# A change to a kernel

A Trainium2 kernel in raw Bass. Each change is traced through the code before it is run; then its result is given, and at the end why.

## The inputs

From the reference program:

~~~python
D_MODEL = 1024
BATCH = 1
SEQ = 256
DEPTH = 4
N_MIXERS = 3
BLOCK = 128
ROPE_THETA = 10000.0
NORM_EPS = 1e-6
A_HEADS = 8
A_HEAD_DIM = D_MODEL // (2 * A_HEADS)
A_V_DIM = 2 * A_HEAD_DIM
A_IN = 4 * A_HEADS * A_HEAD_DIM + A_HEADS * A_V_DIM
B_HEADS = 16
B_HEAD_DIM = D_MODEL // B_HEADS
B_IN = 3 * B_HEADS * B_HEAD_DIM
C_HEADS = 16
C_KV_HEADS = 2
C_GROUP = C_HEADS // C_KV_HEADS
C_HEAD_DIM = 64
WINDOW = 128
C_IN = (C_HEADS + 2 * C_KV_HEADS) * C_HEAD_DIM
ROPE_DIM = 64
FFN_HIDDEN = -(-8 * D_MODEL // (3 * 256)) * 256
N_A = (DEPTH + 2) // 3
N_B = (DEPTH + 1) // 3
N_C = DEPTH // 3
DEPTH_2 = 1
PLE_DIM = 256
HEAD_DIM = 64
ATTN_WIDTH = D_MODEL // 2
ATTN_HEADS = ATTN_WIDTH // HEAD_DIM
SSM_WIDTH = D_MODEL - ATTN_WIDTH
SSM_GROUP = 16
SSM_GROUPS = SSM_WIDTH // SSM_GROUP
SSM_STATE = 64
MIX_WIDTH = ATTN_WIDTH + SSM_WIDTH
IN_WIDTH = 4 * ATTN_WIDTH + 2 * SSM_WIDTH
DILATED_CONFIGS = ((128, 1), (512, 4), (2048, 16))
BLOCK_Q = 128
EPS = 1e-6
DT_MIN = 1e-3
def setup_inputs(seed=0):
    out = dict(first_inputs(seed))
    for name, value in second_inputs(seed + 1).items():
        if name != "x":
            out[name + "_2"] = value
    return out
def setup_inputs(seed=0):
    import zlib
    import numpy as np
    out = dict(_drawn_inputs(seed))
    spreads = {}
    factors = {'c_sinks': 3.933,
     'mix_norm_2': 8.0,
     'q_norm_2': 8.0,
     'k_norm_2': 8.0,
     'lambda_re_2': 64.0,
     'lambda_im_2': 64.0,
     'log_dt_2': 64.0,
     'b_re_2': 64.0,
     'b_im_2': 64.0,
     'c_re_2': 64.0,
     'c_im_2': 64.0,
     'w_glu_2': 4.431,
     'b_glu_2': 64.0,
     'ple_norm_2': 64.0,
     'p_2': 2.914,
     'w_ple_gate_2': 4.347,
     'w_ple_proj_2': 2.92}
    for name, (base, spread) in spreads.items():
        noise = np.random.default_rng([zlib.crc32(name.encode()), seed]).standard_normal(out[name].shape)
        drawn = base * np.exp(spread * noise) if base else spread * noise
        out[name] = __import__('jax').numpy.asarray(drawn.astype(out[name].dtype))
    for name, factor in factors.items():
        out[name] = (out[name] * factor).astype(out[name].dtype)
    return out
~~~

## The kernel

This version passes the check below. Parts that the changes do not touch are left out, as marked.

~~~python
import math
from contextlib import ExitStack
import numpy as np
import concourse.bass as bass
from concourse import mybir
F32 = mybir.dt.float32
F32R = mybir.dt.float32r
I32 = mybir.dt.int32
ALU = mybir.AluOpType
ACT = mybir.ActivationFunctionType
AX = mybir.AxisListType.X
P = 128
TOK = 256
M = TOK // P
D = 1024
KT = D // P
HALF = 32
HD = 64
# ... lines 19 to 22 left out
RING = 3
UNIT = 2048
DEPTH = 4
SSM_COL = 512
CH = 16
TILES = 16
# ... lines 29 to 74 left out
D_GROUPS = (("q", 0), ("k", 0), ("q", 2), ("k", 2), ("q", 4), ("q", 6), ("k", 4), ("k", 6))
# ... lines 76 to 86 left out
PROJ, OUT_A, GLU, OUT_S = L_UNITS, L_UNITS + 1, L_UNITS + 3, L_UNITS + 4
RAW_UNITS = 4
C_ACC = {(0, 0): 0, (0, 1): 7, (1, 0): 1, (1, 1): 2}
def col_units(cols):
    out = []
    for c in range(0, cols, 512):
        n = min(512, cols - c)
        kt = UNIT // n
        out.append([(c, n, k, kt) for k in range(0, KT, kt)])
    return out
def in_chunks(kind):
    if kind == "window":
        return [[(c, 256, 0, KT)] for c in (1024, 0, 256, 512, 768)]
    chunks = col_units(MIXER[kind]["cols"])
    return [chunks[c] for c in D_ORDER]
def out_chunks():
    first, second = col_units(D)
    return [[first[0], second[0]], [first[1], second[1]]]
G_ROWS = 4 * DEPTH + 2
MIX_ROW, PLE_ROW = 4 * DEPTH, 4 * DEPTH + 1
# ... lines 107 to 113 stand in the diff
        for _ in range(NCH - 1):
            out += gate_up + [(None, 0, 4)]
# ... lines 116 to 121 left out
def build(nc, a, out, layers=DEPTH):
    ctx = ExitStack()
    with ctx:
        def sb(name, shape, dt=F32):
            return ctx.enter_context(nc.sbuf_tensor(name, shape, dt))
        def sem(name):
            return ctx.enter_context(nc.semaphore(name))
# ... lines 129 to 132 left out
        tok = sb("tok", [P, M, D])
        xt_head = sb("xt_head", [P, KT, TOK], F32R)
        xt_rest = sb("xt_rest", [P, KT, TOK], F32R)
# ... lines 136 to 141 left out
        scr_v = sb("scr_v", [P, 2, 512])
# ... lines 143 to 183 left out
        gain_t = sb("gain_t", [P, KT, G_ROWS])
        rstd_post = sb("rstd_post", [P, M])
        rcp_l = sb("rcp_l", [P, 2, 4])
        PAR = 2 * TILES + 4 + 4 + 2
        s5_par_t = sb("s5_par_t", [P, PAR])
# ... lines 189 to 198 left out
        gain_rows = scr_a[0:MIX_ROW, :]
# ... lines 200 to 230 left out
        ps = ctx.enter_context(nc.psum_tensor("ps", [P, 8, 512], F32))
# ... lines 232 to 241 left out
        const_in = sem("const_in")
        ident_in = sem("ident_in")
        masks_in = sem("masks_in")
# ... lines 245 to 251 stand in the diff
        head_done = sem("head_done")
        rest_done = sem("rest_done")
        unit_used = sem("unit_used")
        evac_v = sem("evac_v")
        rope_made = sem("rope_made")
        rope_added = sem("rope_added")
# ... lines 258 to 263 left out
        gain_rows_in = sem("gain_rows_in")
        gain_turned = sem("gain_turned")
        late_rows_in = sem("late_rows_in")
        late_turned = sem("late_turned")
        late_there = sem("late_there")
# ... lines 269 to 272 left out
        xt_ready = sem("xt_ready")
        xt_head_done = sem("xt_head_done")
        xt_rest_done = sem("xt_rest_done")
# ... lines 276 to 290 left out
        trig_done = sem("trig_done")
# ... lines 292 to 346 left out
        OUT_UNITS = sum(len(c) for c in col_units(D))
        FFN_UNITS = 3 * NCH
        TOTAL = sum(units_of(k) + OUT_UNITS + FFN_UNITS for k in layer_names) + units_of("dilated") + 1 + OUT_UNITS + 1 + OUT_UNITS
# ... lines 350 to 354 left out
        FIRST_GATE = TOTAL - OUT_UNITS
# ... lines 356 to 366 left out
        def quarters(u):
            return 4 * u if u <= FIRST_RAW else 4 * (u - RAW_UNITS)
        TURNS = sum({"diff": 8, "stick": len(B_TURNS), "window": 5}[k] for k in layer_names) + 9
        GLU_AT = ((4, 0), (5, 0), (7, 0), (7, TOK))
# ... lines 371 to 376 stand in the diff
            return [tiles2(t_[:, 512 * half:512 * half + 512]) for t_ in tabs[g]]
        GATE_TURNS = ((0, 0), (1, 0), (0, 1), (1, 1))
        def raw(u):
# ... lines 380 to 385 stand in the diff
            return [(slice(n * t, n * t + n), gain_t[:, k0 + t, row:row + 1], 1 if n == 512 else t % 2) for t in range(kt)]
        def acc_bank(kind, m, c):
            return {"diff": 2 + 2 * m + c, "stick": 2 + m + 2 * c, "window": C_ACC[m, c]}[kind]
# ... lines 389 to 398 left out
        def diff_turned(i):
            what, first = D_GROUPS[i]
# ... lines 401 to 429 left out
        def cols_of(c):
            return slice(512 * c, 512 * c + 512)
# ... lines 432 to 441 left out
        @block.sync
# ... lines 443 to 450 stand in the diff
                elif u == FIRST_GATE + RING:
                    sp.wait_ge(unit_used, FIRST_GATE - RING + 1)
                elif u >= RING and raw_unit(u - RING):
                    sp.wait_ge(unit_used, u - RING + 1)
# ... lines 455 to 461 stand in the diff
                s = kmaj(w)[:, k:k + kt, c:c + n]
                load(u, 0, v[:, 0:kt // 2, :], s[:, 0:kt // 2, :], v[:, kt // 2:kt, :], s[:, kt // 2:kt, :])
            u = 0
            for li, kind in enumerate(layer_names):
                for w, chunks in ((w_in[kind][inst[li]], in_chunks(kind)), (w_out[kind][inst[li]], out_chunks())):
                    for chunk in chunks:
                        for c, n, k, kt in chunk:
# ... lines 469 to 475 stand in the diff
                gate, up, down = (kmaj(a[f"ffn_w_{n}"][li]) for n in ("gate", "up", "down"))
                def load_gu(u, more, k, col):
# ... lines 478 to 494 left out
            first, second = out_chunks()
# ... lines 496 to 501 left out
            for i, (c, m, lo, hi, _) in enumerate(LAST_PARTS):
                w = slice(512 * c + lo, 512 * c + hi)
                sp.wait_ge(x_out, i + 1)
                sp.dma_start(out[0, P * m:P * m + P, w], x[:, m, w]).then_inc(out_done, 16)
            sp.wait_ge(out_done, 16 * len(LAST_PARTS))
# ... lines 507 to 512 left out
        def _(pool):
# ... lines 514 to 550 left out
            def s5_loads():
                pool.memset(qkv[:, 0, 1536:2560], 0.0).then_inc(wide_zero, 1)
                for r_, n_ in enumerate(("re", "im")):
# ... lines 554 to 559 stand in the diff
            for r_, name in enumerate(("lambda_re_2", "lambda_im_2")):
                pool.dma_start(s5_rows[TILES * r_:TILES * r_ + TILES, :], a[name][0].rearrange("(i g) n -> i (g n)", g=2)).then_inc(late_rows_in, 16)
# ... lines 562 to 573 left out
            pool.tensor_copy(ident_r[:, :], C("ident"))
# ... lines 575 to 627 left out
        def _(act):
# ... lines 629 to 638 left out
            def head(u, more=0, between=None, some=(0, 4)):
                if isinstance(more, int) and more == 0 and u >= TOTAL:
                    return
                s = u % RING
# ... lines 643 to 650 stand in the diff
                    act.wait_ge(unit_used, u - RING + 1 + more * RING)
                for i, (w, by, count) in enumerate(quarters_of(u, some)[0]):
                    if between and i == 1:
                        between()
                    ins = act.activation(w_head[:, s, w], raw(u)[:, w], ACT.Copy, scale=1.0 if by is None else by)
                    if count:
                        ins.then_inc(head_done, count)
            def entry(by_half, split=None, norm=True, groups=range(4), there=None):
                for g in groups:
                    n["xt"] += 1
                    act.wait_ge(xt_ready, n["xt"])
                    act.activation(group(xt_head, g, by_half), group_bank(g, by_half), ACT.Copy).then_inc(xt_head_done, 1)
                    if g == 1 and split is not None:
                        head(split)
                if norm:
                    square_of_x(0, there)
                    square_of_x(1, there)
            def gate_turned(i):
                m, c = GATE_TURNS[i]
                n["xt"] += 1
                act.wait_ge(xt_ready, n["xt"])
                act.activation(group(xt_head, 2 * m + c, True), group_bank(i, True), ACT.Copy).then_inc(xt_head_done, 1)
            def square_of_x(m, there=None):
# ... lines 674 to 680 stand in the diff
                for m, c, bank, ready in some:
                    act.wait_ge(*(ready if isinstance(ready, tuple) else (bank_ready, n["bank"] + ready)))
# ... lines 683 to 700 left out
            def window(u):
                def turned(i):
                    n["turn"] += 1
                    act.wait_ge(turn_ready, n["turn"])
                    act.activation(win_turned(i), ps[:, 6, :].rearrange("p (t c) -> p t c", t=2), ACT.Copy).then_inc(turn_used, 1)
                def spread_out(t):
                    act.wait_ge(t_ready, n["pair"] + t + 1)
                    if t >= 4:
                        act.wait_ge(o_ready, n["o"] + t - 3)
                    for c in range(2):
                        last = act.activation(win_p(t)[:, 384 * c:384 * c + 384], win_s(t)[:, c, 0:384], ACT.Copy)
                    last.then_inc(t_done, 1)
# ... lines 713 to 786 left out
            def diff(u, first):
# ... lines 788 to 793 left out
                def turned(i):
                    n["turn"] += 1
                    act.wait_ge(turn_ready, n["turn"])
                    act.activation(diff_turned(i), ps[:, diff_turn_bank(i), :].rearrange("p (t c) -> p t c", t=2), ACT.Copy).then_inc(turn_used, 1)
                def spread_out(t):
                    act.wait_ge(t_ready, n["pair"] + t + 1)
                    act.activation(spread(t), ps[:, 5, 0:384], ACT.Copy).then_inc(t_done, 1)
# ... lines 801 to 815 left out
                def xt(g):
                    n["xt"] += 1
                    act.wait_ge(xt_ready, n["xt"])
                    act.activation(group(xt_head, g, False), diff_xt(g), ACT.Copy).then_inc(xt_head_done, 1)
                for s in range(12):
# ... lines 821 to 830 left out
                    if 5 <= s < 11:
# ... lines 832 to 837 stand in the diff
                        for t in range(4):
# ... lines 839 to 852 left out
            def stick(u):
# ... lines 854 to 860 left out
                def turned(i, bank):
                    n["turn"] += 1
                    act.wait_ge(turn_ready, n["turn"])
                    act.activation(diff_turned(i), ps[:, bank, :].rearrange("p (t c) -> p t c", t=2), ACT.Copy).then_inc(turn_used, 1)
# ... lines 865 to 966 left out
            def dilated(u):
# ... lines 968 to 971 left out
                def turned(dst, bank, by=1.0):
                    n["turn"] += 1
                    act.wait_ge(turn_ready, n["turn"])
                    act.activation(dst, ps[:, bank, :].rearrange("p (t c) -> p t c", t=2), ACT.Copy, scale=by).then_inc(turn_used, 1)
# ... lines 976 to 994 left out
                def spread_out(t):
                    act.wait_ge(t_ready, n["pair"] + t + 1)
                    if t:
                        act.wait_ge(o_ready, n["o"] + t)
                    for c in range(2):
                        last = act.activation(d_spread[c], ps[:, 2 + c, 0:MAP], ACT.Copy)
                    last.then_inc(t_done, 1)
# ... lines 1002 to 1051 left out
                proj_copied(1)
                turned(gs_t[:, 2:4, :], 7)
# ... lines 1054 to 1063 stand in the diff
                head(u + OUT_S)
                head(u + OUT_S + 1)
# ... lines 1066 to 1079 left out
            def rotary():
                act.wait_ge(ang_done, 1)
                act.activation(cosb[:, :, 0:HALF], ang[:, 1, :, :], ACT.Sin)
                act.activation(cosb[:, :, HALF:HD], ang[:, 1, :, :], ACT.Sin)
                act.activation(sinb[:, :, 0:HALF], ang[:, 0, :, :], ACT.Sin, scale=-1.0)
                act.activation(sinb[:, :, HALF:HD], ang[:, 0, :, :], ACT.Sin).then_inc(trig_done, 1)
# ... lines 1086 to 1099 stand in the diff
                if kind == "diff":
                    u = diff(u, li == 0)
                elif kind == "stick":
# ... lines 1103 to 1118 left out
            for j, m, lo, hi, ready in LAST_PARTS:
                act.wait_ge(*((bank_ready, n["bank"] + ready) if ready < 3 else (unit_used, u + ready - 1)))
                act.activation(qkv[:, m, 512 * j + lo:512 * j + hi], ps[:, 2 * j + m + lo // 256, 0:hi - lo], ACT.Sigmoid, scale=rstd_x[:, m:m + 1]).then_inc(evac_a, 1)
            assert u + 4 == TOTAL
        @block.vector
        def _(dve):
# ... lines 1125 to 1129 left out
            def rest(u, more=0, some=(0, 4)):
# ... lines 1131 to 1133 left out
                these, there = quarters_of(u, some)
# ... lines 1135 to 1144 left out
            def xt_rest_of(g, by_half):
                n["xt"] += 1
                dve.wait_ge(xt_head_done, n["xt"])
                dve.tensor_tensor(group(xt_rest, g, by_half), group_bank(g, by_half), group(xt_head, g, by_half).bitcast(F32),
                                  ALU.subtract).then_inc(xt_rest_done, 1)
# ... lines 1150 to 1317 left out
            def dilated(u):
# ... lines 1319 to 1383 left out
                def ssm_rest_of(j):
                    dve.wait_ge(ssm_head, j + 1)
                    dve.tensor_tensor(xt_rest[:, 4 + j, :], gs_t[:, j, :], xt_head[:, 4 + j, :].bitcast(F32), ALU.subtract).then_inc(ssm_rest, 1)
# ... lines 1387 to 1411 left out
                turned_in(5)
# ... lines 1413 to 1420 stand in the diff
                gated(3)
                turned_in(7)
# ... lines 1423 to 1440 left out
                def added(m, c, there):
                    w = cols_of(c)
                    dve.wait_ge(*there)
# ... lines 1444 to 1460 left out
            def window(u):
# ... lines 1462 to 1473 left out
                def peak(t):
                    b, scale = t % 2, HD ** -0.5
# ... lines 1476 to 1538 left out
            def diff(u, li, o_before):
# ... lines 1540 to 1582 left out
                def xt(g):
                    n["xt"] += 1
                    dve.wait_ge(xt_head_done, n["xt"])
# ... lines 1586 to 1593 stand in the diff
                        xt(1)
                        xt(0)
# ... lines 1596 to 1616 left out
            def stick(u):
# ... lines 1618 to 1626 left out
                def turned_out(j):
                    dve.wait_ge(unit_used, u + 2 * j + 2)
                    what, scale = (k_t, 1.0) if j % 2 else (q_t, HD ** -0.5)
                    by = rstd_row[:, :].unsqueeze(1).to_broadcast([P, 2, TOK])
                    for b in range(2):
                        first = 4 * (j // 2) + 2 * b
# ... lines 1633 to 1673 left out
            def ffn(u, widen=False):
# ... lines 1675 to 1689 left out
                def hidt(c, more=0):
                    dve.wait_ge(hidt_head, f + c + 1 + more)
                    dve.tensor_tensor(in_order(ht_rest), arrived, in_order(ht_head).bitcast(F32), ALU.subtract).then_inc(hidt_rest, 1)
# ... lines 1693 to 1718 left out
                dve.tensor_tensor(LAST_HT[1], ps[:, 6, :].rearrange("p (t c) -> p t c", t=2), LAST_HT[0].bitcast(F32), ALU.subtract)\
                   .then_inc(hidt_rest, 1)
# ... lines 1721 to 1732 stand in the diff
            for m in range(M):
                last = dve.tensor_scalar(ang[:, 0, m, :], C("inv_freq"), pos_f[:, m:m + 1], None, ALU.mult)
# ... lines 1735 to 1737 left out
            step(dve.tensor_scalar(ang[:, 2:4, :, :], ang[:, 2:4, :, :], ROUND, None, ALU.subtract))
            f2 = lambda lo: ang[:, lo:lo + 2, :, :].rearrange("p a m h -> p (a m h)")
# ... lines 1740 to 1760 stand in the diff
                if kind == "diff":
                    u = diff(u, li, o_a[li] - 8)
                elif kind == "stick":
# ... lines 1764 to 1779 left out
        def _(pe):
            n = dict(xt=0, turn=0, ev_a=0, ev_v=0, rope=0, tok=0, x=0, o_a=0, o_v=0, pair=0, o=0, ffn=0)
            ident = C("ident")
            def product(out_, kmaj_tiles, t, m, s, off, width, first, last):
                hd, rt = (x_[:, t, P * m:P * m + P] for x_ in kmaj_tiles)
                wh, wr = w_head[:, s, off:off + width], w_rest[:, s, off:off + width]
                pe.matmul(out_, hd, wh, start=first, stop=False)
                pe.matmul(out_, hd, wr, start=False, stop=False)
                return pe.matmul(out_, rt, wh, start=False, stop=last)
            def by_heads(out_, kmaj_tiles, t, m, s, off, width, first=False):
                return pe.matmul(out_, kmaj_tiles[0][:, t, P * m:P * m + P], w_head[:, s, off:off + width], start=first, stop=False)
            def by_w_rest(out_, kmaj_tiles, t, m, s, off, width, last=False):
                return pe.matmul(out_, kmaj_tiles[0][:, t, P * m:P * m + P], w_rest[:, s, off:off + width], start=False, stop=last)
            def by_x_rest(out_, kmaj_tiles, t, m, s, off, width, last=False):
                return pe.matmul(out_, kmaj_tiles[1][:, t, P * m:P * m + P], w_head[:, s, off:off + width], start=False, stop=last)
            def part(which, w, out_, m, t, s, off, width, last=False):
                return pe.matmul(out_, (xt_head, xt_rest)[which][:, t, P * m:P * m + P], w[:, s, off:off + width], start=False, stop=last)
            XT = (xt_head, xt_rest)
# ... lines 1798 to 1811 left out
            def late_entry(u, half_ready=None):
                base = entering["base"]
                def heads(g):
                    half, m = g % 2, g // 2
                    pe.wait_ge(xt_head_done, base + g + 1)
                    for t in range(4):
                        pe.wait_ge(head_done, quarters(u + half) + t + 1)
                        by_heads(ps[:, m, :], XT, 4 * half + t, m, (u + half) % RING, 512 * t, 512, half + t == 0)
                def w_rests(g, last=False):
                    half, m = g % 2, g // 2
                    for t in range(4):
                        pe.wait_ge(rest_done, quarters(u + half) + t + 1)
                        ins = by_w_rest(ps[:, m, :], XT, 4 * half + t, m, (u + half) % RING, 512 * t, 512, last and t == 3)
                    return ins
                def x_rests(g, last=False):
                    half, m = g % 2, g // 2
                    pe.wait_ge(xt_rest_done, base + g + 1)
                    for t in range(4):
                        ins = by_x_rest(ps[:, m, :], XT, 4 * half + t, m, (u + half) % RING, 512 * t, 512, last and t == 3)
                    return ins
# ... lines 1832 to 1847 left out
            def narrow_entry(u, posts):
                base = entering["base"]
# ... lines 1850 to 1857 left out
                def heads(g):
                    pe.wait_ge(xt_head_done, base + g + 1)
                    part_of(0, w_head, g, head_done)
                def w_rests(g):
                    part_of(0, w_rest, g, rest_done)
                def x_rests(g, last=False):
                    pe.wait_ge(xt_rest_done, base + g + 1)
                    return part_of(1, w_head, g, None, last)
# ... lines 1866 to 1881 left out
                x_rests(3, True).then_inc(unit_used, 1)
            def closing_products(kind, u, xt, second, after_turns):
                def bank(m, c):
                    return ps[:, acc_bank(kind, m, c), :]
                pe.wait_ge(xt_head_done, xt + 4)
# ... lines 1887 to 1889 left out
                for c in range(2):
                    for k in (6, 7):
                        by_w_rest(bank(0, c), XT, k, 0, (u + c) % RING, 512 * (k % 4), 512)
                    pe.wait_ge(xt_rest_done, xt + 4)
# ... lines 1894 to 1896 left out
                for c in range(2):
                    for k in range(second[c], KT):
                        if c == 1 and k == KT - after_turns:
                            first_half_turned()
                        last = product(bank(1, c), XT, k, 1, (u + c) % RING, 512 * (k % 4), 512, k == 0, k == KT - 1)
# ... lines 1902 to 1941 stand in the diff
                        pe.wait_ge(rest_done, quarters(u) + t + 1)
                        last = product(ps[:, 2, :], XT, k0 + t, 0, u % RING, width * t, width, k0 + t == 0, k0 + t == KT - 1)
# ... lines 1944 to 1956 left out
            def gains_turned():
                pe.wait_ge(gain_rows_in, 16)
                R = MIX_ROW
                for k in range(KT):
                    last = pe.transpose(ps[:, 5, R * k:R * k + R], gain_rows[:, P * k:P * k + P], ident[0:R, 0:R])
                last.then_inc(gain_turned, 1)
            def late_rows_turned():
                pe.wait_ge(late_rows_in, 16 * 10)
                R = G_ROWS - MIX_ROW
                for k in range(KT):
                    pe.transpose(ps[:, 5, R * k:R * k + R], late_rows[:, P * k:P * k + P], ident[0:R, 0:R])
                pe.transpose(ps[:, 5, KT * R:KT * R + PAR], s5_rows, ident[0:PAR, 0:PAR]).then_inc(late_turned, 1)
# ... lines 1969 to 1976 left out
            def dilated(u):
# ... lines 1978 to 2025 left out
                def weights_turned(t):
                    pe.wait_ge(e_done, pair + t + 1)
                    for c in range(2):
                        for i, src in enumerate((d_seg(1, c)[:, 0:P], d_seg(1, c)[:, P:2 * P], d_seg(0, c))):
                            last = pe.transpose(ps[:, 2 + c, P * i:P * i + P], src, ident)
                    last.then_inc(t_ready, 1)
# ... lines 2032 to 2041 left out
                def o_turn(g):
                    pe.wait_ge(tok_ready, tok_ + 2 * g + 2)
                    for t in range(2):
                        for m in range(M):
                            k = 2 * g + t
# ... lines 2047 to 2053 stand in the diff
                    raw_there(u + PROJ)
                    for j in range(2):
# ... lines 2056 to 2060 left out
                def out_a(c, tiles, m):
                    unit = u + OUT_A + c
# ... lines 2063 to 2075 left out
                def out_s(c, m, between=None):
                    unit = u + OUT_S + c
                    for t in range(4):
# ... lines 2079 to 2081 left out
                        pe.wait_ge(rest_done, quarters(unit) + 2 * (t // 2) + 2)
                        last = product(ps[:, out_unit(c, m), :], XT, 4 + t, m, unit % RING, 512 * t, 512, False, t == 3)
                    last.then_inc(unit_used if m else bank_ready, 1)
                def out_s_both(c):
                    unit = u + OUT_S + c
# ... lines 2087 to 2166 left out
                pe.wait_ge(t_done, pair + 3)
                scores(3)
# ... lines 2169 to 2178 stand in the diff
                for m in range(M):
                    out_a(1, (0, 1), m)
# ... lines 2181 to 2194 left out
                there, base = xs(), n["xt"]
                def turned(i):
                    m, c = GATE_TURNS[i]
                    pe.wait_ge(*there[i])
                    if i >= 2:
                        pe.wait_ge(xt_rest_done, base + i - 1)
                    for t in range(4):
                        last = pe.transpose(ps[:, 6 + i % 2, P * t:P * t + P], x[:, m, P * (4 * c + t):P * (4 * c + t) + P], ident)
                    last.then_inc(xt_ready, 1)
                    n["xt"] += 1
                def gate_products(i):
                    m, c = GATE_TURNS[i]
                    unit = u + OUT_S + 2 + c
                    pe.wait_ge(xt_head_done, base + i + 1)
                    for t in range(4):
                        pe.wait_ge(head_done, quarters(unit) + t + 1)
                        by_heads(ps[:, m, :], XT, 4 * c + t, m, unit % RING, 512 * t, 512, c + t == 0)
                    for t in range(4):
                        pe.wait_ge(rest_done, quarters(unit) + t + 1)
                        by_w_rest(ps[:, m, :], XT, 4 * c + t, m, unit % RING, 512 * t, 512)
                    pe.wait_ge(xt_rest_done, base + i + 1)
# ... lines 2216 to 2225 left out
                turned(3)
                gate_products(1).then_inc(unit_used, 1)
                gate_products(2)
# ... lines 2229 to 2235 stand in the diff
                def unit(s):
# ... lines 2237 to 2239 left out
                    for t in range(4):
                        pe.wait_ge(rest_done, 4 * (u + s) + t + 1)
                        for m in range(M):
                            last = product(ps[:, 2 * (j % 2) + m, :], XT, 4 * half + t, m, (u + s) % RING, 512 * t, 512,
                                           half + t == 0, half == 1 and t == 3)
                    last.then_inc(unit_used, 1)
# ... lines 2246 to 2252 stand in the diff
                    elif i not in D_SIDE and i:
# ... lines 2254 to 2259 left out
                def scores(t):
                    if t == 0:
                        pe.wait_ge(const_in, 16)
# ... lines 2263 to 2274 left out
                def weights_turned(t):
                    if t == 0:
                        pe.wait_ge(turn_used, tr + 3)
                    elif t == 3:
                        pe.wait_ge(turn_used, tr + 8)
                    if t:
                        pe.wait_ge(t_done, pair + t)
                    pe.wait_ge(w_done, pair + t + 1)
                    for i in range(3):
                        last = pe.transpose(ps[:, 5, P * i:P * i + P], mix[:, t % 2, P * i:P * i + P], ident)
                    last.then_inc(t_ready, 1)
# ... lines 2286 to 2297 left out
                def tok_turned(g):
# ... lines 2299 to 2307 left out
                    last.then_inc(xt_ready, 1)
                def out_tile(unit_, c, t, m):
                    return product(ps[:, 2 + 2 * m + c, :], XT, t, m, unit_ % RING, 512 * (t % 4), 512, t == 0, t == KT - 1)
                def out_products(unit_, c, k, m):
                    out_tile(unit_, c, k, m)
# ... lines 2313 to 2318 stand in the diff
                        scores(s - 4)
# ... lines 2320 to 2329 left out
                pe.wait_ge(rest_done, 4 * (u + 13))
                pe.wait_ge(evac_a, ev_a + 2)
                pe.wait_ge(xt_rest_done, xt + 2)
# ... lines 2333 to 2337 left out
                pe.wait_ge(rest_done, 4 * (u + 14))
# ... lines 2339 to 2345 left out
                pe.wait_ge(rest_done, 4 * (u + 15))
                pe.wait_ge(xt_rest_done, xt + 3)
# ... lines 2348 to 2396 left out
                def weights_turned(t):
                    pe.wait_ge(e_done, pair + t + 1)
                    b = t % 2
                    for c in range(2):
                        for i, run in enumerate((seg(pr, b, 1, c)[:, 0:P], seg(pr, b, 1, c)[:, P:2 * P], seg(pr, b, 0, c))):
                            last = pe.transpose(win_s(t)[:, c, P * i:P * i + P], run, ident)
                    last.then_inc(t_ready, 1)
# ... lines 2404 to 2607 left out
            def ffn(u):
# ... lines 2609 to 2627 left out
                def down(u, c, more=0, first=False):
                    pe.wait_ge(hidt_rest, f + c + 1 + more)
                    tiles = [(t, m, j) for t in range(2) for m in range(M) for j in range(2)]
# ... lines 2631 to 2685 left out
            for li, kind in enumerate(layer_names):
                m_ = MIXER[kind]
                if kind == "window":
                    narrow_entry(u, 2 * li)
# ... lines 2690 to 2699 stand in the diff
                    u = window(u)
                late_entry(u)
# ... lines 2702 to 2723 left out
~~~

## The check

Each version is built for the chip and then run in the instruction-level simulator with its race detector on. The run must end, and the outputs must be finite and agree with the reference within bounds. A version can fail by a data race, a semaphore race, a deadlock, NaN or inf, wrong values, a read of memory that it has not written, or a refusal by the build. The simulator fills memory that was never written with NaN and refuses most reads of bytes that still belong to an earlier tile. The race detector takes semaphore waits and drains, with what follows from them, as order. Queue order serves between TensorE's matmuls and transposes, except in the row-tile case below; on another engine it does not order a compute instruction's write after an earlier compute instruction's read, whatever the distance. It also counts as data races, when nothing orders them, two engines on one PSUM bank and 32-partition quadrant, reads included; two matmuls from different row tiles of one tiling mode into one bank and quadrant; and two Pool instructions in which different Q7 cores both read or both write the same 16 partitions, the cores being counted from each operand's start partition. A wait on an engine's compute instruction covers its earlier compute instructions. Most reads of SBUF or PSUM bytes last written under another tensor's name are refused, padding included.

## Change 1, to the kernel above

~~~diff
--- before.py
+++ after.py
@@ -107,7 +107,7 @@
 def weight_units():
     out = []
     for li, kind in enumerate(LAYERS):
-        out += [(4 * li, k, kt) for ch in in_chunks(kind) for _, _, k, kt in ch]
+        out += [(4 * li if li else None, k, kt) for ch in in_chunks(kind) for _, _, k, kt in ch]
         out += [(None, k, kt) for ch in out_chunks() for _, _, k, kt in ch]
         gate_up = [(4 * li + 2, k, 4) for k in (0, 4)]
         out += gate_up
@@ -245,7 +245,9 @@
         masks_done = sem("masks_done")
         pos_in = sem("pos_in")
         small_in = sem("small_in")
-        x_in = [sem(f"x_in{m}") for m in range(M)]
+        x_in = [sem(f"x_in{g}") for g in range(2 * M)]
+        first_in = sem("first_in")
+        fill_there = sem("fill_there")
         gain_in = sem("gain_in")
         raw_in = [sem(f"raw_in{i}") for i in range(RING)]
         gate_raw_in = sem("gate_raw_in")
@@ -371,6 +373,8 @@
         def glu_bank(j):
             bank, at = GLU_AT[j]
             return ps[:, bank, at:at + TOK]
+        def raw_count(u):
+            return 32 * (u // RING + 1) - (0 if u % RING else 16)
         def raw_unit(u):
             return FIRST_RAW <= u < FIRST_RAW + RAW_UNITS
         def half_tiles(g, half):
@@ -380,6 +384,8 @@
             return qkv[:, 0, 0:UNIT] if u == FIRST_GATE else w_raw[:, u % RING, :]
         def pieces(u):
             row, k0, kt = WEIGHTS[u]
+            if u == 0:
+                return [(slice(512 * t, 512 * t + 512), None, 1) for t in range(4)]
             if row is None:
                 return [(slice(1024 * h, 1024 * h + 1024), None, 2) for h in range(2)]
             n = UNIT // kt
@@ -443,8 +449,10 @@
         def _(sp):
             first = CONSTS["inv_freq"][1]
             sp.dma_start(const[:, 0:first], a["constants"][:, 0:first]).then_inc(ident_in, 16)
-            sp.dma_start(gain_rows, a["norm_gains"].rearrange("l r d -> (l r) d")).then_inc(gain_rows_in, 16)
-            sp.dma_start(x[:, 0, :], a["x"][0, 0:P, :]).then_inc(x_in[0], 16)
+            def x_load(g):
+                m, w = g // 2, cols_of(g % 2)
+                sp.dma_start(x[:, m, w], a["x"][0, P * m:P * m + P, w]).then_inc(x_in[g], 16)
+            x_load(0)
             def load(u, more, dst1, src1, dst2, src2):
                 if u == FIRST_GATE:
                     sp.wait_ge(tok_ready, TOK_PARTS)
@@ -455,7 +463,9 @@
                 elif u >= RING:
                     sp.wait_ge(rest_done, quarters(u - RING) + 4 + more * 4)
                 there = gate_raw_in if u == FIRST_GATE else raw_in[u % RING]
-                sp.dma_start(dst1, src1).then_inc(there, 16)
+                sp.dma_start(dst1, src1).then_inc(there if u else first_in, 16)
+                if u == 0:
+                    x_load(2)
                 sp.dma_start(dst2, src2).then_inc(there, 16)
             def load_cols(u, w, c, n, k, kt):
                 v = raw(u).rearrange("p (t n) -> p t n", n=n)
@@ -469,7 +479,8 @@
                             load_cols(u, w, c, n, k, kt)
                             u += 1
                             if u == 1:
-                                sp.dma_start(x[:, 1, :], a["x"][0, P:2 * P, :]).then_inc(x_in[1], 16)
+                                x_load(1)
+                                x_load(3)
                             if u == 3:
                                 sp.dma_start(const[:, first:N_CONST], a["constants"][:, first:N_CONST]).then_inc(const_in, 16)
                                 sp.dma_start(masks_raw, a["constants"][:, N_CONST:]).then_inc(masks_in, 16)
@@ -554,6 +565,7 @@
                     pool.dma_start(b_in[:, r_, :, :], a[f"b_{n_}_2"][0].rearrange("(i g) n c -> (g n) i c", g=2)).then_inc(s5_in2, 16)
                     pool.dma_start(c_in[:, r_, :, :], a[f"c_{n_}_2"][0].rearrange("g c n -> (g c) n").rearrange("(k p) n -> p k n", p=P))\
                         .then_inc(s5_in2, 16)
+            pool.wait_ge(raw_in[0], 16)
             pool.dma_start(pos_i[:, :], a["positions"][0].rearrange("(m p) -> p m", p=P), allow_slow_non_contiguous=True).then_inc(pos_in, 16)
             for r_, name in enumerate(("mix_norm_2", "ple_norm_2")):
                 pool.dma_start(late_rows[r_:r_ + 1, :], a[name]).then_inc(late_rows_in, 16)
@@ -643,8 +655,10 @@
                 assert not raw_unit(u)
                 if u == FIRST_GATE:
                     act.wait_ge(gate_raw_in, 32)
+                elif u == 0 and isinstance(more, int) and more == 0 and some[0] == 0:
+                    act.wait_ge(first_in, 16)
                 else:
-                    act.wait_ge(raw_in[s], 32 * (u // RING + (0 if u == FIRST_GATE + RING else 1)) + more * 32)
+                    act.wait_ge(raw_in[s], raw_count(u) - (32 if u == FIRST_GATE + RING else 0) + more * 32)
                 if u == FIRST_GATE:
                     act.wait_ge(unit_used, u - 3 * RING + 1)
                 elif u >= RING:
@@ -674,7 +688,8 @@
                 if n["x"]:
                     act.wait_ge(x_ready, n["x"] - 4 + (there or (2, 4))[m])
                 else:
-                    act.wait_ge(x_in[m], 16)
+                    act.wait_ge(x_in[2 * m], 16)
+                    act.wait_ge(x_in[2 * m + 1], 16)
                 n["sq"] += 1
                 square(x[:, m, :], sq4[:, m, 0:1], (sq_done, n["sq"]))
             def squares_of(some):
@@ -832,6 +847,8 @@
                         spread_out(s - 5)
                     if s >= 4:
                         exp(s - 4)
+                    if first and s == 0:
+                        rotary()
                     if first and s == 2:
                         lambdas()
                     if s == 10:
@@ -1054,10 +1071,10 @@
                 spread_out(2)
                 o_copied(0)
                 exp(3)
-                spread_out(3)
                 act.preload_act_table_set("gelu_and_others")
                 gelu(0)
                 gelu(1)
+                spread_out(3)
                 gelu(2)
                 o_copied(1)
                 gelu(3)
@@ -1086,14 +1103,26 @@
             def lambdas():
                 act.wait_ge(lam_sum, 1)
                 act.activation(lam_e[:, :, :], lam_s[:, :, :], ACT.Exp).then_inc(lam_exp, 1)
-            entry(True, norm=False, groups=(0, 1))
+            def first_heads(g):
+                n["xt"] += 1
+                act.wait_ge(xt_ready, n["xt"])
+                for t in range(4):
+                    k = 4 * (g % 2) + t
+                    last = act.activation(xt_head[:, k, P * (g // 2):P * (g // 2) + P], ps[:, 6 + g // 2, P * t:P * t + P], ACT.Copy,
+                                          scale=gain_t[:, k, 0:1])
+                last.then_inc(xt_head_done, 1)
+            act.dma_start(gain_rows, a["norm_gains"].rearrange("l r d -> (l r) d")).then_inc(gain_rows_in, 16)
             act.wait_ge(gain_there, 1)
-            head(0)
+            first_heads(0)
+            head(0, some=(0, 2))
+            first_heads(2)
+            head(0, some=(2, 4))
+            first_heads(1)
             head(1)
-            rotary()
-            entry(True, norm=False, groups=(2,))
+            first_heads(3)
             head(2)
-            entry(True, groups=(3,))
+            square_of_x(0)
+            square_of_x(1)
             u = 0
             for li, kind in enumerate(layer_names):
                 n["rstd"] += 1
@@ -1413,8 +1442,8 @@
                 peak(2)
                 gated(1)
                 turned_out(5)
+                turned_in(6)
                 peak(3)
-                turned_in(6)
                 gated(2)
                 y_out(2)
                 turned_out(6)
@@ -1586,8 +1615,13 @@
                     dve.tensor_tensor(group(xt_rest, g, False), diff_xt(g), group(xt_head, g, False).bitcast(F32), ALU.subtract)\
                        .then_inc(xt_rest_done, 1)
                 for s in range(12):
+                    if li == 0 and s == 1:
+                        dve.wait_ge(trig_done, 1)
+                        dve.wait_ge(const_in, 16)
                     if s in (1, 2, 5, 7):
                         chunk_out(s // 2)
+                    if li == 0 and s == 2:
+                        late_copies()
                     if s >= 4:
                         peak(s - 4)
                     if s == 11:
@@ -1721,12 +1755,26 @@
                 rest(v + 6 + RING, some=(2, 4))
                 n["ffn"] += 1
                 return u + FFN_UNITS
+            def first_rest(g):
+                n["xt"] += 1
+                dve.wait_ge(xt_head_done, n["xt"])
+                for t in range(4):
+                    k, w = 4 * (g % 2) + t, slice(P * (g // 2), P * (g // 2) + P)
+                    last = dve.scalar_tensor_tensor(xt_rest[:, k, w], ps[:, 6 + g // 2, P * t:P * t + P], gain_t[:, k, 0:1],
+                                                    xt_head[:, k, w].bitcast(F32), ALU.mult, ALU.subtract)
+                last.then_inc(xt_rest_done, 1)
+            dve.memset(scr_v[:, 0, 0:2 * P], 0.0).then_inc(fill_there, 1)
             dve.wait_ge(gain_turned, 1)
             dve.tensor_copy(gain_t[:, :, 0:MIX_ROW], ps[:, 5, 0:KT * MIX_ROW].rearrange("p (k r) -> p k r", k=KT)).then_inc(gain_there, 1)
             dve.wait_ge(gain_there, 1)
-            xt_rest_of(0, True)
-            xt_rest_of(1, True)
-            rest(0)
+            first_rest(0)
+            rest(0, some=(0, 2))
+            first_rest(2)
+            rest(0, some=(2, 4))
+            first_rest(1)
+            rest(1)
+            first_rest(3)
+            rest(2)
             dve.wait_ge(ident_in, 16)
             dve.wait_ge(pos_in, 16)
             step(dve.tensor_copy(pos_f[:, :], pos_i[:, :]))
@@ -1740,21 +1788,16 @@
             for part in (PI_A, PI_B, PI_C):
                 step(dve.scalar_tensor_tensor(f2(0), f2(2), -part, f2(0), ALU.mult, ALU.add))
             dve.tensor_scalar(f2(0), f2(0), 3.1415925, -3.1415925, ALU.min, ALU.max).then_inc(ang_done, 1)
-            rest(1)
-            R = KT * (G_ROWS - MIX_ROW)
-            dve.wait_ge(late_turned, 1)
-            dve.tensor_copy(gain_t[:, :, MIX_ROW:G_ROWS], ps[:, 5, 0:R].rearrange("p (k r) -> p k r", k=KT))
-            dve.tensor_copy(s5_par_t[:, :], ps[:, 5, R:R + PAR]).then_inc(late_there, 1)
-            xt_rest_of(2, True)
-            rest(2)
-            xt_rest_of(3, True)
             norm_of_x()
+            def late_copies():
+                R = KT * (G_ROWS - MIX_ROW)
+                dve.wait_ge(late_turned, 1)
+                dve.tensor_copy(gain_t[:, :, MIX_ROW:G_ROWS], ps[:, 5, 0:R].rearrange("p (k r) -> p k r", k=KT))
+                dve.tensor_copy(s5_par_t[:, :], ps[:, 5, R:R + PAR]).then_inc(late_there, 1)
             o_a, o_sum = {}, 0
             for li, kind in enumerate(layer_names):
                 o_sum += 8 if kind == "diff" else 0
                 o_a[li] = o_sum
-            dve.wait_ge(trig_done, 1)
-            dve.wait_ge(const_in, 16)
             u = 0
             for li, kind in enumerate(layer_names):
                 m_ = MIXER[kind]
@@ -1902,40 +1945,66 @@
                     last.then_inc(unit_used, 1)
                 if not after_turns:
                     first_half_turned()
-            def entry(u, waits, by_half, second=1, between=lambda: None):
-                def transposes(g):
-                    pe.wait_ge(*waits[g])
+            def opening():
+                def filled(count):
+                    for _ in range(count):
+                        pe.matmul(ps[:, 4, 0:P], scr_v[:, 0, 0:P], scr_v[:, 0, P:2 * P], start=True, stop=True)
+                def turned(g):
+                    pe.wait_ge(x_in[g], 16)
                     if n["xt"] >= 2:
                         pe.wait_ge(xt_rest_done, n["xt"] - 1)
-                    if by_half:
-                        blocks = [(4 * (g % 2) + t, g // 2) for t in range(4)]
-                    else:
-                        blocks = [(2 * g + t, m) for t in range(2) for m in range(M)]
-                    for i, (k, m) in enumerate(blocks):
-                        last = pe.transpose(ps[:, 6 + g % 2, P * i:P * i + P], (x if by_half else tok)[:, m, P * k:P * k + P], ident)
+                    for t in range(4):
+                        k, m = 4 * (g % 2) + t, g // 2
+                        last = pe.transpose(ps[:, 6 + m, P * t:P * t + P], x[:, m, P * k:P * k + P], ident)
                     last.then_inc(xt_ready, 1)
                     n["xt"] += 1
-                def products(g):
-                    half = g % 2 if by_half else g // 2
-                    unit = u + second * half
-                    pe.wait_ge(xt_rest_done, base + g + 1)
-                    for t in range(4) if by_half else (2 * (g % 2), 2 * (g % 2) + 1):
-                        pe.wait_ge(rest_done, quarters(unit) + t + 1)
-                        for m in (g // 2,) if by_half else range(M):
-                            last = product(ps[:, m, :], XT, 4 * half + t, m, unit % RING, 512 * t, 512,
-                                           half + t == 0, half == 1 and t == 3)
-                    if g == 3 or g == (2 if by_half else 1):
-                        last.then_inc(unit_used, 1)
-                base = n["xt"]
-                transposes(0)
-                transposes(1)
-                products(0)
-                between()
-                transposes(2)
-                products(1)
-                transposes(3)
-                products(2)
-                products(3)
+                def heads(g, tiles=range(4)):
+                    half, m = g % 2, g // 2
+                    for t in tiles:
+                        pe.wait_ge(head_done, 4 * half + t + 1)
+                        by_heads(ps[:, m, :], XT, 4 * half + t, m, half, 512 * t, 512, half + t == 0)
+                def x_rests(g, tiles=range(4)):
+                    half, m = g % 2, g // 2
+                    for t in tiles:
+                        by_x_rest(ps[:, m, :], XT, 4 * half + t, m, half, 512 * t, 512)
+                def w_rests(g, tiles=range(4)):
+                    half, m = g % 2, g // 2
+                    for t in tiles:
+                        pe.wait_ge(rest_done, 4 * half + t + 1)
+                        last = by_w_rest(ps[:, m, :], XT, 4 * half + t, m, half, 512 * t, 512, half == 1 and t == 3)
+                    return last
+                pe.wait_ge(fill_there, 1)
+                filled(5)
+                gains_turned()
+                filled(2)
+                turned(0)
+                filled(3)
+                pe.wait_ge(xt_head_done, 1)
+                heads(0, (0, 1))
+                pe.wait_ge(xt_rest_done, 1)
+                x_rests(0, (0, 1))
+                turned(2)
+                w_rests(0, (0, 1))
+                heads(0, (2, 3))
+                x_rests(0, (2, 3))
+                w_rests(0, (2, 3))
+                turned(1)
+                pe.wait_ge(xt_head_done, 2)
+                heads(2)
+                pe.wait_ge(xt_rest_done, 2)
+                x_rests(2)
+                w_rests(2).then_inc(unit_used, 1)
+                turned(3)
+                pe.wait_ge(xt_head_done, 3)
+                heads(1)
+                pe.wait_ge(xt_rest_done, 3)
+                x_rests(1)
+                w_rests(1)
+                pe.wait_ge(xt_head_done, 4)
+                heads(3)
+                pe.wait_ge(xt_rest_done, 4)
+                x_rests(3)
+                w_rests(3).then_inc(unit_used, 1)
             def last_gate(u):
                 for c, width, k0, kt in col_units(D)[1]:
                     for t in range(kt):
@@ -2047,7 +2116,7 @@
                             last = pe.transpose(ps[:, 7, TOK * t + P * m:TOK * t + P * m + P], tok[:, m, P * k:P * k + P], ident)
                     last.then_inc(o_turned, 1)
                 def raw_there(unit):
-                    pe.wait_ge(raw_in[unit % RING], 32 * (unit // RING + 1))
+                    pe.wait_ge(raw_in[unit % RING], raw_count(unit))
                 def raw_w(unit, at, width):
                     return w_raw[:, unit % RING, at:at + width]
                 def project(m):
@@ -2169,10 +2238,10 @@
                 pe.wait_ge(o_there, 1)
                 values(2)
                 readout(2)
-                weights_turned(3)
                 pe.wait_ge(proj_out, 2 * M)
                 for m in range(M):
                     out_a(0, (0, 1), m)
+                weights_turned(3)
                 driven(7)
                 pe.wait_ge(o_done_v, n["o_v"] + 3)
                 values(3)
@@ -2229,7 +2298,7 @@
                 gate_products(3).then_inc(unit_used, 1)
                 n["turn"] += 9
                 return u + OUT_S + 2
-            def diff(u):
+            def diff(u, first):
                 tr, pair, xt, tok_, rope_, ev_a = (n[k] for k in ("turn", "pair", "xt", "tok", "rope", "ev_a"))
                 i_ = MAP * MASKS.index("window")
                 mask = masks_r[:, i_ + P:i_ + MAP]
@@ -2246,7 +2315,7 @@
                 def turn_group(i):
                     what, first = D_GROUPS[i]
                     pe.wait_ge(rope_added, rope_ + M * (D_CHUNK[i] + 1))
-                    if i == 7:
+                    if i == 2:
                         pe.wait_ge(late_there, 1)
                     if i == 7:
                         pe.wait_ge(t_done, pair + 3)
@@ -2313,6 +2382,8 @@
                     return out_tile(unit_, c, k + 1, m)
                 for s in range(2, 12):
                     unit(s)
+                    if first and s == 3:
+                        late_rows_turned()
                     for i in D_SLOT.get(s, ()):
                         turn_group(i)
                     if s >= 4:
@@ -2690,10 +2761,9 @@
                 elif li:
                     late_entry(u)
                 else:
-                    gains_turned()
-                    entry(u, [(x_in[0], 16)] * 2 + [(x_in[1], 16)] * 2, True, between=late_rows_turned)
+                    opening()
                 if kind == "diff":
-                    u = diff(u)
+                    u = diff(u, li == 0)
                 elif kind == "stick":
                     u = stick(u)
                 else:
~~~

### Trace

1. Hunks in the diff's order.
 - `weight_units`: the gain row is None for layer 0's input units.
 - Semaphores: `x_in` becomes four; `first_in` and `fill_there` are new.
 - `raw_count`; `pieces(0)` gives four 512-column pieces.
 - sync: x in four parts; unit 0's first half increments `first_in`.
 - gpsimd: a wait on `raw_in[0]` before `positions`.
 - scalar: `head` waits; `square_of_x` waits on two x parts; `rotary` goes into diff s=0; `spread_out(3)` goes after two gelus; `first_heads`; DMA of `gain_rows`.
 - vector: `turned_in(6)` before `peak(3)`; trig and const waits at s=1; `late_copies` at s=2; `first_rest`; memset of `scr_v`.
 - tensor: `opening`; `raw_there`; `weights_turned(3)` after `out_a(0)`; `late_there` at i=2; `late_rows_turned` at s=3.

2. Counts on `raw_in`. Unit 0 now gives slot 0 only 16, unit 3 gives 32. `raw_count(0)`=16, `raw_count(3)`=64-16=48, `raw_count(1)`=32, `raw_count(4)`=64. Totals after each unit match. FIRST_GATE uses `gate_raw_in`, and FIRST_GATE+3 = TOTAL-1 subtracts 32, as before. Could unit 3's DMA satisfy the wait for unit 0? Its load waits for `rest_done` of unit 0, so no. The gpsimd wait for 16 is met by the first increment only.

3. Unit 0 halves. kt=4, n=512: the first DMA fills columns 0:1024, pieces t=0,1. `head(0, some=(0, 2))` waits `first_in` 16; `some=(2, 4)` has some[0]=2 and takes `raw_in[0]` at 16. Each piece counts 1, so `head_done` reads 1,2,3,4. Input units 1 and up of layer 0 come as two halves of count 2: 6, 8. `head_done >= 4*half+t+1` is met at 6 for both t=0 and t=1, whose columns the first half covers. `quarters_of` and the body of `rest` are left out.

4. Gains. Is the layer-0 gain applied exactly once? `first_heads` writes round(gain * xT), with scale `gain_t[:, k, 0:1]`, a [P,1] operand. `first_rest` computes `(ps * gain) - head`. All layer-0 input units have row None, so the weights are unscaled. The scaled product equals the old one. ACT waits `gain_there`, and the vector queue waits on its own increment too. `gain_t` row 0 is among the rows written by the first copy. The vector operands are one PSUM tensor and one SBUF tensor, which is legal.

5. Opening, banks and counts. Tensor order of turns is 0, 2, 1, 3; ACT `first_heads` and vector `first_rest` use the same order.
 - turned(0): bank 6. turned(2): bank 7, n=1, no wait, bank unused. turned(1): n=2, waits `xt_rest_done` 1, the last reader of bank 6. turned(3): waits 2, the last reader of bank 7.
 - While `first_rest(0)` reads bank 6, ACT reads bank 7: separate banks. ACT reads bank 6 again only after turned(1), which followed `first_rest(0)`.
 - heads wait 1,2,3,4 on `xt_head_done` for g 0,2,1,3; x_rests likewise on `xt_rest_done`.
 - Bank 0 starts once (half+t==0 for g 0) and bank 1 once (g 2). The tiles of g 0 come as 0,1 then 2,3 without another start. `w_rests(1)` and `w_rests(3)` stop. All three terms are present for each tile.
 - `unit_used` gets 1 after g 0 and 2 (unit 0), and 1 after g 1 and 3 (unit 1).

6. Fill matmuls read `scr_v[:, 0, 0:256]`, written by the memset and guarded by `fill_there`. They write bank 4, which nobody reads. Does a later vector write of `scr_v` race with filled(3)? `first_rest(2)` needs `xt_head_done` 2, hence `xt_ready` 2 from turned(2), issued after every fill; the vector engine is past that before its later scratch writes, provided `rest(0)` writes none, as its name and operands suggest. Each fill is a whole start/stop group, so bank 4 keeps no open sum.

7. `gain_rows` in `scr_a`: ACT's own DMA writes it, the tensor engine waits `gain_rows_in`, and ACT's squares come after `gain_there`. The `ident_in` wait of the tensor queue is in left-out lines; `gains_turned` never held it and is unedited.

8. x parts. `turned(g)` waits `x_in[g]`, with m=g//2 and columns g%2, matching `x_load`. Squares wait both parts of m. Later vector work on x follows `sq_done` through `norm_of_x`.

9. Rotary. ACT s=0 waits `ang_done`; the vector engine makes ang before `norm_of_x`, whose squares ACT issued before diff. So neither waits on the other in a ring. The first reader of cos and sin is `chunk_out(0)` at s=1, after `trig_done`. Other readers come after `rope_made`.

10. Late rows. The tensor queue at s=3 has issued `unit(2)` and `unit(3)`, then `late_rows_turned` into bank 5. The vector queue at s=2 runs `chunk_out(1)`, which needs unit 3, then `late_copies`. No ring there. Who uses bank 5 first afterwards? `weights_turned(0)` writes bank 5 and waits `turn_used` tr+3, so turn 2 uses it; turn 7 waits `t_done` pair+3 for it. The new `if i == 2` wait on `late_there` stands exactly there. Could turn 2 come before s=3 and hang? By the column layout (q and k in separate 512-column chunks), turn 1 should need k's chunk through `rope_added`, hence units 2 and 3, so turn 2 comes no earlier than slot 3, after `late_rows_turned`. D_SLOT is left out. The old bank-5 contents were read before `gain_there`, long ordered.

11. Do the late rows survive until s=3? The home of `late_rows` and `s5_rows` is left out. `gain_rows` takes every column of `scr_a` from partition 0, and the transposes pair `late_rows` with `ident[0:R, 0:R]`, so it should start at partition 0 also; the squares' scratch is then not its home if that is `scr_a`. A home in the columns of qkv that chunk 0 writes would be overwritten by it; nothing printed shows one. This remains open.

12. Dilated, tensor queue. Moving `weights_turned(3)` takes the `e_done` pair+4 wait from in front of `out_a(0)`. Does `out_a(0)` write a bank that `exp(3)` reads? `scores(3)` waits `t_done` pair+3, the release of banks 2 and 3, which suggests that scores live in 2+c. Formerly `out_a(0)` was issued while `weights_turned(3)` still held banks 2 and 3 unread, so it writes others. Its own waits are printed only in part; `proj_out` comes from copies before `exp(3)` on ACT.

13. Dilated, ACT: gelu(0) and gelu(1) precede `spread_out(3)`. They should need readouts 0 and 1, while the tensor queue issues `readout(2)` before `weights_turned(3)`. `values(3)` still follows. On vector, `turned_in(6)` before `peak(3)` would hang only if its source needed `exp(3)`; the first tensor wait on `exp(3)` is in `weights_turned(3)`, followed by `driven(7)`, not 6. Copy after the gelu table preload is safe: the Trainium skill's ScalarE page says that every set holds copy.

14. Weighing. No printed line yields a fault. Open are the homes of the late rows and the inner waits of the dilated layer. The riskiest new access is the later transpose into bank 5, closed by `pe.wait_ge(late_there, 1)` at i == 2. A pass is forecast; a data race through an unseen alias is the main alternative, then a hang in the dilated layer.

Verdict before the run: it passes the check (chance of passing: 77 in 100).

### Result

The version passed the check. It also gave the right result on a Trainium2 chip.

## Why change 1 passed

A near version failed with a data race:

~~~text
PsumBankConflict: PSUM bank conflict (core 0): PE WRITE(ps) and the earlier DVE READ(ps) both use PSUM bank 5, partitions 0-31, and nothing orders them: the earlier instruction is DVE instruction #70 and engine PE is only synchronized with DVE instructions through #66.
Prior Instruction I-3060 : DVE TensorCopy out=[dt.float32@s5_par_t_set:[[42, 128], [1, 42]]] in=[dt.float32@ps_set+2576:[[4096, 128], [1, 42]]]  update:S[late_there]++1
[cut]
~~~

From that version to this one:

~~~diff
--- before.py
+++ after.py
@@ -1621,5 +1621,5 @@
                     if s in (1, 2, 5, 7):
                         chunk_out(s // 2)
-                    if li == 0 and s == 3:
+                    if li == 0 and s == 2:
                         late_copies()
                     if s >= 4:
@@ -2316,5 +2316,5 @@
                     what, first = D_GROUPS[i]
                     pe.wait_ge(rope_added, rope_ + M * (D_CHUNK[i] + 1))
-                    if i == 7:
+                    if i == 2:
                         pe.wait_ge(late_there, 1)
                     if i == 7:
~~~

The place most easily broken is PSUM bank 5 in layer 0. `late_rows_turned()` fills it after `unit(3)`, `late_copies()` reads it on VectorE, and a TensorE write reuses it soon after. In the passing version `if i == 2:` with `pe.wait_ge(late_there, 1)` holds that turn until the second copy, which increments `late_there`, is done.

The near version waited only at `i == 7` and issued `late_copies()` at `s == 3`. Its message names the read: `s5_par_t` from `ps_set+2576`. Since 2576 = 5*512 + 16, with 16 = KT * 2 and PAR = 42, this is the second copy. The TensorE writer was synchronized only through VectorE #66, and the copy is #70. `rope_added` covers the chunk work but not this copy. The writer is likely turn 2, because `weights_turned(0)` waits for `tr + 3` before it writes bank 5; `diff_turn_bank` is not printed.

Moving the copies to `s == 2` puts them directly after `chunk_out(1)`. That alone gives no wait; `late_there` gives the order. Either edit alone was not run. The deciding rule comes from the PSUM page and the message: two engines on one bank and quadrant must be ordered, reads included.

The trace in hindsight. Step 10 decided it: it found the reuse of bank 5 and closed it with the `late_there` wait at `i == 2`, the line that the near version lacks. Step 6 is false where it says of bank 4 "which nobody reads": `acc_bank("diff", 1, 0)` is 2 + 2 = 4, and `GLU_AT` also holds bank 4. Only the fill results go unread, and `out_tile` starts its group with `t == 0`.

Steps 3, 6, 7, 10, 11, 12 and 13 rested partly on left-out lines or guesses: `quarters_of` and `rest`, the `ident_in` wait, `D_SLOT`, the home of the late rows, and the inner waits of the dilated layer. The pass settles these for this check, and the chip run gave the right result.

To carry over. When a copy out of a PSUM bank is moved later into a pipeline, find the next writer of that bank on another engine and check that what it waits for, directly or through another engine, covers the copy, such as the copy's own semaphore or one incremented by a later compute instruction of the copying engine, not only one incremented by earlier work.
